# Alternating PSUM output quadrants for the first two block-inverse levels of the gated delta-rule layer, with matching ScalarE and VectorE evacuations

A Trainium2 kernel in raw Bass, reviewed for correctness before it was run.

## The reference

~~~python
import math
import jax, jax.numpy as jnp
from jax import lax
import numpy as np
D_MODEL = 1024
BATCH = 1
SEQ = 1024
DEPTH = 2
N_MIXERS = 4
BLOCK = 128
CONV_K = 4
ROPE_THETA = 10000.0
EPS = 1e-6
LN_EPS = 1e-5
DEEPNORM_ALPHA = (2 * DEPTH) ** 0.25
DEEPNORM_BETA = (8 * DEPTH) ** -0.25
GDN_HEADS = 8
GDN_DK = 128
GDN_DV = 128
GDN_CHUNK = 64
GDN_QK = GDN_HEADS * GDN_DK
GDN_V = GDN_HEADS * GDN_DV
GDN_CONV = 2 * GDN_QK + GDN_V
GDN_IN = GDN_CONV + GDN_V + 2 * GDN_HEADS
SWA_HEADS = 16
SWA_KV_HEADS = 2
SWA_HD = 64
SWA_WINDOW = 128
SWA_Q = SWA_HEADS * SWA_HD
SWA_KV = SWA_KV_HEADS * SWA_HD
SWA_IN = SWA_Q + 2 * SWA_KV + SWA_Q
FOX_HEADS = 16
FOX_HD = 64
FOX_W = FOX_HEADS * FOX_HD
FOX_IN = 4 * FOX_W + FOX_HEADS
MLSTM_HEADS = 8
MLSTM_DQK = 64
MLSTM_DV = 128
MLSTM_CHUNK = 64
MLSTM_QKW = MLSTM_HEADS * MLSTM_DQK
MLSTM_V = MLSTM_HEADS * MLSTM_DV
MLSTM_IN = 2 * MLSTM_QKW + 3 * MLSTM_V + 2 * MLSTM_HEADS
kernel_name = "hybrid_interleaved_gdn_swa_fox_mlstm"
def _n_of(kind):
    return (DEPTH - kind + N_MIXERS - 1) // N_MIXERS
def _rmsnorm(x, g):
    xf = x.astype(jnp.float32)
    y = xf * lax.rsqrt(jnp.mean(xf * xf, axis=-1, keepdims=True) + EPS)
    return (y * g.astype(jnp.float32)).astype(x.dtype)
def _layernorm(x, g, b):
    xf = x.astype(jnp.float32)
    mu = jnp.mean(xf, axis=-1, keepdims=True)
    var = jnp.mean(jnp.square(xf - mu), axis=-1, keepdims=True)
    y = (xf - mu) * lax.rsqrt(var + LN_EPS) * g.astype(jnp.float32) + b.astype(jnp.float32)
    return y.astype(x.dtype)
def _l2norm(x):
    return x * lax.rsqrt(jnp.sum(x * x, axis=-1, keepdims=True) + EPS)
def _causal_conv_silu(x, w):
    ch = x.shape[-1]
    y = lax.conv_general_dilated(
        x, w[:, None, :].astype(x.dtype), window_strides=(1,),
        padding=[(CONV_K - 1, 0)], dimension_numbers=("NWC", "WIO", "NWC"),
        feature_group_count=ch)
    return jax.nn.silu(y)
def _rope(x, pos):
    half = x.shape[-1] // 2
    inv = ROPE_THETA ** (-jnp.arange(half, dtype=jnp.float32) / half)
    ang = pos.astype(jnp.float32)[:, None] * inv[None, :]
    cos = jnp.cos(ang)[None, :, None, :]
    sin = jnp.sin(ang)[None, :, None, :]
    xf = x.astype(jnp.float32)
    x1, x2 = xf[..., :half], xf[..., half:]
    return jnp.concatenate([x1 * cos - x2 * sin, x2 * cos + x1 * sin], axis=-1).astype(x.dtype)
def _chunk_heads(t, n, c, h, d):
    return t.astype(jnp.float32).reshape(t.shape[0], n, c, h, d).transpose(0, 3, 1, 2, 4)
def _chunk_gate(g, n, c):
    return g.reshape(g.shape[0], n, c, g.shape[-1]).transpose(0, 3, 1, 2)
def _unchunk(o):
    n, b, h, c, d = o.shape
    return o.transpose(1, 0, 3, 2, 4).reshape(b, n * c, h, d)
def _gated_deltanet(x, w_in, conv_w, a_log, dt_bias, norm_g, w_out):
    f32 = jnp.float32
    bsz, t_len, _ = x.shape
    H, DK, DV, C = GDN_HEADS, GDN_DK, GDN_DV, GDN_CHUNK
    n = t_len // C
    qkv, z, beta_logit, a_logit = jnp.split(
        x @ w_in, [GDN_CONV, GDN_CONV + GDN_V, GDN_CONV + GDN_V + H], axis=-1)
    qkv = _causal_conv_silu(qkv, conv_w)
    q, k, v = jnp.split(qkv, [GDN_QK, 2 * GDN_QK], axis=-1)
    q = _l2norm(_chunk_heads(q, n, C, H, DK)) * DK ** -0.5
    k = _l2norm(_chunk_heads(k, n, C, H, DK))
    v = _chunk_heads(v, n, C, H, DV)
    beta = _chunk_gate(jax.nn.sigmoid(beta_logit.astype(f32)), n, C)
    g = -jnp.exp(a_log.astype(f32)) * jax.nn.softplus(a_logit.astype(f32) + dt_bias.astype(f32))
    gc = jnp.cumsum(_chunk_gate(g, n, C), axis=-1)
    causal = jnp.tril(jnp.ones((C, C), bool))
    strict = jnp.tril(jnp.ones((C, C), bool), -1)
    decay = jnp.exp(jnp.where(causal, gc[..., :, None] - gc[..., None, :], -jnp.inf))
    kb = k * beta[..., None]
    lmat = jnp.where(strict, jnp.einsum("bhnid,bhnjd->bhnij", kb, k) * decay, 0.0)
    rhs = jnp.concatenate([v * beta[..., None], kb * jnp.exp(gc)[..., None]], axis=-1)
    uw = lax.linalg.triangular_solve(lmat, rhs, left_side=True, lower=True, unit_diagonal=True)
    u, w = uw[..., :DV], uw[..., DV:]
    qk = jnp.where(causal, jnp.einsum("bhnid,bhnjd->bhnij", q, k) * decay, 0.0)
    q_dec = q * jnp.exp(gc)[..., None]
    g_last = gc[..., -1]
    k_dec = k * jnp.exp(g_last[..., None] - gc)[..., None]
    def step(state, xs):
        qk_n, q_n, u_n, w_n, kd_n, gl_n = xs
        v_new = u_n - jnp.einsum("bhcd,bhde->bhce", w_n, state)
        o = jnp.einsum("bhcd,bhde->bhce", q_n, state) + jnp.einsum("bhij,bhje->bhie", qk_n, v_new)
        state = state * jnp.exp(gl_n)[..., None, None] + jnp.einsum("bhcd,bhce->bhde", kd_n, v_new)
        return state, o
    xs = tuple(jnp.moveaxis(a, 2, 0) for a in (qk, q_dec, u, w, k_dec, g_last))
    _, o = lax.scan(step, jnp.zeros((bsz, H, DK, DV), f32), xs)
    o = _rmsnorm(_unchunk(o), norm_g).reshape(bsz, t_len, GDN_V)
    o = o * jax.nn.silu(z.astype(f32))
    return o.astype(x.dtype) @ w_out
def _swa_sinks(x, w_in, sinks, w_out, pos):
    f32 = jnp.float32
    bsz, t_len, _ = x.shape
    H, KVH, HD, W = SWA_HEADS, SWA_KV_HEADS, SWA_HD, SWA_WINDOW
    G = H // KVH
    nb = t_len // W
    q, k, v, z = jnp.split(x @ w_in, [SWA_Q, SWA_Q + SWA_KV, SWA_Q + 2 * SWA_KV], axis=-1)
    q = _rope(q.reshape(bsz, t_len, H, HD), pos)
    k = _rope(k.reshape(bsz, t_len, KVH, HD), pos)
    v = v.reshape(bsz, t_len, KVH, HD)
    qb = q.reshape(bsz, nb, W, KVH, G, HD)
    def with_prev(a):
        ab = a.reshape(bsz, nb, W, KVH, HD)
        prev = jnp.pad(ab, ((0, 0), (1, 0), (0, 0), (0, 0), (0, 0)))[:, :-1]
        return jnp.concatenate([prev, ab], axis=2)
    kb, vb = with_prev(k), with_prev(v)
    s = jnp.einsum("bnqhgd,bnkhd->bnhgqk", qb, kb).astype(f32) * HD ** -0.5
    qi = jnp.arange(W)[:, None]
    kj = jnp.arange(2 * W)[None, :]
    rel = qi + W - kj
    blk = jnp.arange(nb)[:, None, None]
    valid = (rel >= 0) & (rel < W) & (blk * W + kj - W >= 0)
    s = jnp.where(valid[None, :, None, None], s, -jnp.inf)
    sink = jnp.broadcast_to(sinks.astype(f32).reshape(KVH, G)[None, None, :, :, None, None],
                            s.shape[:-1] + (1,))
    p = jax.nn.softmax(jnp.concatenate([s, sink], axis=-1), axis=-1)[..., :-1]
    o = jnp.einsum("bnhgqk,bnkhd->bnqhgd", p.astype(vb.dtype), vb).reshape(bsz, t_len, SWA_Q)
    return (o * jax.nn.silu(z)) @ w_out
def _forgetting_attention(x, w_in, f_bias, q_norm_g, k_norm_g, w_out):
    f32 = jnp.float32
    bsz, t_len, _ = x.shape
    H, HD = FOX_HEADS, FOX_HD
    q, k, v, z, f_logit = jnp.split(x @ w_in, [FOX_W, 2 * FOX_W, 3 * FOX_W, 4 * FOX_W], axis=-1)
    q = _rmsnorm(q.reshape(bsz, t_len, H, HD), q_norm_g)
    k = _rmsnorm(k.reshape(bsz, t_len, H, HD), k_norm_g)
    v = v.reshape(bsz, t_len, H, HD)
    log_f = jax.nn.log_sigmoid(f_logit.astype(f32) + f_bias.astype(f32))
    cum = jnp.cumsum(log_f, axis=1).transpose(0, 2, 1)
    scale = HD ** -0.5
    outs = []
    for nblk in range(t_len // BLOCK):
        lo, hi = nblk * BLOCK, (nblk + 1) * BLOCK
        s = jnp.einsum("bqhd,bkhd->bhqk", q[:, lo:hi], k[:, :hi]).astype(f32) * scale
        bias = cum[:, :, lo:hi, None] - cum[:, :, None, :hi]
        mask = jnp.arange(lo, hi)[:, None] >= jnp.arange(hi)[None, :]
        p = jax.nn.softmax(jnp.where(mask, s + bias, -jnp.inf), axis=-1)
        outs.append(jnp.einsum("bhqk,bkhd->bqhd", p.astype(v.dtype), v[:, :hi]))
    o = jnp.concatenate(outs, axis=1).reshape(bsz, t_len, FOX_W)
    return (o * jax.nn.silu(z)) @ w_out
def _mlstm(x, w_in, conv_w, gate_bias, norm_g, w_out):
    f32 = jnp.float32
    bsz, t_len, _ = x.shape
    H, DQK, DV, C = MLSTM_HEADS, MLSTM_DQK, MLSTM_DV, MLSTM_CHUNK
    n = t_len // C
    qk, v, o_logit, z, gates = jnp.split(
        x @ w_in, [2 * MLSTM_QKW, 2 * MLSTM_QKW + MLSTM_V, 2 * MLSTM_QKW + 2 * MLSTM_V,
                   2 * MLSTM_QKW + 3 * MLSTM_V], axis=-1)
    q, k = jnp.split(_causal_conv_silu(qk, conv_w), 2, axis=-1)
    q = _chunk_heads(q, n, C, H, DQK) * DQK ** -0.5
    k = _chunk_heads(k, n, C, H, DQK)
    v = _chunk_heads(v, n, C, H, DV)
    gates = gates.astype(f32) + gate_bias.astype(f32)
    ig = _chunk_gate(gates[..., :H], n, C)
    lf = jax.nn.log_sigmoid(_chunk_gate(gates[..., H:], n, C))
    b = jnp.cumsum(lf, axis=-1)
    causal = jnp.tril(jnp.ones((C, C), bool))
    d_intra = jnp.where(causal, b[..., :, None] - b[..., None, :] + ig[..., None, :], -jnp.inf)
    m_intra = jnp.max(d_intra, axis=-1)
    qk_s = jnp.einsum("bhnid,bhnjd->bhnij", q, k)
    a_end = b[..., -1:] - b + ig
    m_end = jnp.max(a_end, axis=-1)
    def step(carry, xs):
        c_st, n_st, m_st = carry
        q_n, k_n, v_n, d_n, s_n, mi_n, b_n, ae_n, me_n = xs
        inter = b_n + m_st[..., None]
        m_t = jnp.maximum(inter, mi_n)
        p = s_n * jnp.exp(d_n - m_t[..., None])
        w_inter = jnp.exp(inter - m_t)
        num = w_inter[..., None] * jnp.einsum("bhcd,bhde->bhce", q_n, c_st) + jnp.einsum("bhij,bhje->bhie", p, v_n)
        den = w_inter * jnp.einsum("bhcd,bhd->bhc", q_n, n_st) + jnp.sum(p, axis=-1)
        h = num / jnp.maximum(jnp.abs(den), jnp.exp(-m_t))[..., None]
        m_new = jnp.maximum(b_n[..., -1] + m_st, me_n)
        w_old = jnp.exp(b_n[..., -1] + m_st - m_new)
        w_tok = jnp.exp(ae_n - m_new[..., None])
        c_st = w_old[..., None, None] * c_st + jnp.einsum("bhcd,bhce->bhde", k_n * w_tok[..., None], v_n)
        n_st = w_old[..., None] * n_st + jnp.einsum("bhcd,bhc->bhd", k_n, w_tok)
        return (c_st, n_st, m_new), h
    xs = tuple(jnp.moveaxis(a, 2, 0) for a in (q, k, v, d_intra, qk_s, m_intra, b, a_end, m_end))
    init = (jnp.zeros((bsz, H, DQK, DV), f32), jnp.zeros((bsz, H, DQK), f32), jnp.zeros((bsz, H), f32))
    _, h = lax.scan(step, init, xs)
    h = _rmsnorm(_unchunk(h), norm_g).reshape(bsz, t_len, MLSTM_V)
    h = h * jax.nn.sigmoid(o_logit.astype(f32)) * jax.nn.silu(z.astype(f32))
    return h.astype(x.dtype) @ w_out
def setup_inputs(seed: int = 0) -> dict:
    key = jax.random.key(seed)
    ks = iter(jax.random.split(key, 32))
    def nrm(shape, scale):
        return scale * jax.random.normal(next(ks), shape, jnp.float32)
    na, nb, nc, nd = (_n_of(m) for m in range(N_MIXERS))
    x = nrm((BATCH, SEQ, D_MODEL), 1.0)
    a_w_in = nrm((na, D_MODEL, GDN_IN), D_MODEL ** -0.5)
    a_conv = nrm((na, CONV_K, GDN_CONV), CONV_K ** -0.5)
    a_a_log = jnp.log(jax.random.uniform(next(ks), (na, GDN_HEADS), jnp.float32, 1.0, 16.0))
    dt = jnp.exp(jax.random.uniform(next(ks), (na, GDN_HEADS), jnp.float32, math.log(1e-3), math.log(1e-1)))
    a_dt_bias = dt + jnp.log(-jnp.expm1(-dt))
    a_norm_g = 1.0 + nrm((na, GDN_DV), 0.02)
    a_w_out = nrm((na, GDN_V, D_MODEL), GDN_V ** -0.5 * DEEPNORM_BETA)
    b_w_in = nrm((nb, D_MODEL, SWA_IN), D_MODEL ** -0.5)
    b_sinks = nrm((nb, SWA_HEADS), 0.5)
    b_w_out = nrm((nb, SWA_Q, D_MODEL), SWA_Q ** -0.5 * DEEPNORM_BETA)
    c_w_in = nrm((nc, D_MODEL, FOX_IN), D_MODEL ** -0.5)
    c_f_bias = 2.0 + nrm((nc, FOX_HEADS), 0.5)
    c_q_norm = 1.0 + nrm((nc, FOX_HD), 0.02)
    c_k_norm = 1.0 + nrm((nc, FOX_HD), 0.02)
    c_w_out = nrm((nc, FOX_W, D_MODEL), FOX_W ** -0.5 * DEEPNORM_BETA)
    d_w_in = nrm((nd, D_MODEL, MLSTM_IN), D_MODEL ** -0.5)
    d_conv = nrm((nd, CONV_K, 2 * MLSTM_QKW), CONV_K ** -0.5)
    d_gate_bias = jnp.concatenate([nrm((nd, MLSTM_HEADS), 0.1), 3.0 + nrm((nd, MLSTM_HEADS), 0.5)], axis=-1)
    d_norm_g = 1.0 + nrm((nd, MLSTM_DV), 0.02)
    d_w_out = nrm((nd, MLSTM_V, D_MODEL), MLSTM_V ** -0.5 * DEEPNORM_BETA)
    ln_g = 1.0 + nrm((DEPTH, D_MODEL), 0.02)
    ln_b = nrm((DEPTH, D_MODEL), 0.02)
    return {"x": x,
            "a_w_in": a_w_in, "a_conv": a_conv, "a_a_log": a_a_log, "a_dt_bias": a_dt_bias,
            "a_norm_g": a_norm_g, "a_w_out": a_w_out,
            "b_w_in": b_w_in, "b_sinks": b_sinks, "b_w_out": b_w_out,
            "c_w_in": c_w_in, "c_f_bias": c_f_bias, "c_q_norm": c_q_norm, "c_k_norm": c_k_norm,
            "c_w_out": c_w_out,
            "d_w_in": d_w_in, "d_conv": d_conv, "d_gate_bias": d_gate_bias, "d_norm_g": d_norm_g,
            "d_w_out": d_w_out,
            "ln_g": ln_g, "ln_b": ln_b}
def reference(x, a_w_in, a_conv, a_a_log, a_dt_bias, a_norm_g, a_w_out,
              b_w_in, b_sinks, b_w_out,
              c_w_in, c_f_bias, c_q_norm, c_k_norm, c_w_out,
              d_w_in, d_conv, d_gate_bias, d_norm_g, d_w_out,
              ln_g, ln_b):
    pos = jnp.arange(x.shape[1], dtype=jnp.int32)
    for i in range(DEPTH):
        kind, j = i % N_MIXERS, i // N_MIXERS
        if kind == 0:
            y = _gated_deltanet(x, a_w_in[j], a_conv[j], a_a_log[j], a_dt_bias[j], a_norm_g[j], a_w_out[j])
        elif kind == 1:
            y = _swa_sinks(x, b_w_in[j], b_sinks[j], b_w_out[j], pos)
        elif kind == 2:
            y = _forgetting_attention(x, c_w_in[j], c_f_bias[j], c_q_norm[j], c_k_norm[j], c_w_out[j])
        else:
            y = _mlstm(x, d_w_in[j], d_conv[j], d_gate_bias[j], d_norm_g[j], d_w_out[j])
        x = _layernorm(DEEPNORM_ALPHA * x + y, ln_g[i], ln_b[i])
    return x
_drawn_inputs = setup_inputs
def setup_inputs(seed=0):
    import zlib
    import numpy as np
    out = dict(_drawn_inputs(seed))
    spreads = {}
    factors = {'a_norm_g': 23.321, 'b_sinks': 33.478}
    for name, (base, spread) in spreads.items():
        noise = np.random.default_rng([zlib.crc32(name.encode()), seed]).standard_normal(out[name].shape)
        drawn = base * np.exp(spread * noise) if base else spread * noise
        out[name] = __import__('jax').numpy.asarray(drawn.astype(out[name].dtype))
    for name, factor in factors.items():
        out[name] = (out[name] * factor).astype(out[name].dtype)
    return out
~~~

## The kernel before

This version passed the check below.

Parts that the change does not touch are left out, as marked.

~~~python
from contextlib import ExitStack
import numpy as np
import concourse.bass as bass
from concourse import mybir
F32 = mybir.dt.float32
F32R = mybir.dt.float32r
I32 = mybir.dt.int32
ALU = mybir.AluOpType
ACT = mybir.ActivationFunctionType
P = 128
SEQ = 1024
DM = 1024
NT = SEQ // P
NK = DM // P
HALF = 512
ALPHA = float(4 ** 0.25)
EPS = 1e-6
LN_EPS = 1e-5
NEG = -1e30
GH = 8
CONV_K = 4
QKV_TILES = 3 * GH
TILES = QKV_TILES + GH
GDN_IN = 4112
GATE_COL = 128 * TILES
QKV_GROUPS = 2 * QKV_TILES
SH = 16
HD = 64
KVH = 2
SWA_Z0 = 1280
SCALE = HD ** -0.5
UNITS = SH // 4 * NT
WR = 9
SLICES = 2 * NK
TOKEN_BANKS = (0, 1, 6, 7)
BAND = 5
WIDE = 32 * BAND
GATE_BANK, VALUE_BANK = 0, 5
TURN_BANKS = [(2, 3 if n < 2 * NT else 5)[n % 2] for n in range(3 * NT - 3)] + [5, 5, 6]
PAIRS = UNITS // 2
PASSES = 3
GROUP = NK * PASSES
STEP = 3
SCORE_BANKS = (5, 6, 7, 5)
SPAN = 6 * GROUP
STEPS = [("ABC"[i], c) for c in range(NT) for i in range(3)]
AT_PE = {"TQ": [0.574],
# ... lines 48 to 53 left out
AT_ACT = {"TQ": [0.5875],
# ... lines 55 to 62 left out
AT_DVE = {"TK": [0.9413],
# ... lines 64 to 74 left out
LATE_TURN = [-0.0756, -0.075, 0.1862, 0.163, 0.1672, 0.1091, 0.0694, 0.0478]
LATE_SCAN = [0.1686, 0.15, 0.1458, 0.1, 0.0569, 0.05, 0.0231, 0.0232]
TURN_KINDS = ("TK", "SC", "M", "AQ", "D")
LAG_ACT = {"end": 0.091, "piece": 5.77, "weights": 1.355, "fetch": 1.975}
LAG_DVE = {"piece": 2.083, "low": 4.408}
INPUT_GATE_BANKS = (1, 4)
MASK_AT = 11
FETCH_AT, HIGH_AT, NEXT_AT = 4, 10, 13
FIRST = 2 * GROUP + 7 * STEP
GATE_FROM = 18
GATE_SPLIT = 10
EARLY_LOGITS = 20
OUT_BANKS = (0, 2, 4, 0, 2, 0, 2, 0)
EARLY, EARLY_OUT = (3, 3), (3, 3)
OUT_SLOT = ((0, 1, 2, 0, 1, 0, 1, 3), (0, 1, 0, 1, 0, 1, 0, 1))
# ... lines 90 to 96 left out
APPLIED = [8 * c + 2 * j + b for c in range(2) for b in range(2) for j in range(4)]
APPLY_AT = {4: (0, 2), 5: (4,), 6: (6,), 8: (1, 3), 9: (5, 7), 12: (8, 10), 13: (12,), 14: (14,)}
ZG_SLOT = (0, 1, 2, 3, 4, 0, 2, 2, 4, 3, 0, 2, 1, 4, 5, 5)
# ... lines 100 to 106 left out
def slices_before(n, refill):
# ... lines 108 to 111 left out
    return range(WR, SLICES) if n == refill else ()
def plan(at, lag):
    events = []
    for g in range(2 * TILES):
# ... lines 116 to 131 left out
    for h in range(-1, GH):
        for kind, places in at.items():
            for i, place in enumerate(places):
                if h < 0 and kind != "R":
# ... lines 136 to 141 left out
PE_PLAN, ACT_PLAN, DVE_PLAN = plan(AT_PE, {}), plan(AT_ACT, LAG_ACT), plan(AT_DVE, LAG_DVE)
# ... lines 143 to 150 left out
def hybrid_trunk(nc, x, a_w_in, a_conv, a_a_log, a_dt_bias, a_norm_g, a_w_out, b_w_in, b_sinks, b_w_out,
# ... lines 152 to 155 left out
    blocks_in = nc.dram_tensor("blocks_in", [2, NT * 4, 32, 32], F32).ap()
    gc_rows = nc.dram_tensor("gc_rows", [16, HALF], F32).ap()
    gc_heads = gc_rows.rearrange("(h a) (c j) -> h (a c) j", a=2, c=4)
    blocks_out = nc.dram_tensor("blocks_out", [2, NT * 4, 32, 32], F32).ap()
    v_rows_out = nc.dram_tensor("v_rows_out", [NT, P, P], F32).ap()
    v_turn = nc.dram_tensor("v_turn", [2, P, SEQ], F32).ap()
    ctx = ExitStack()
    with ctx:
        def sem(name):
            return ctx.enter_context(nc.semaphore(name))
        taken = [0]
        def sbuf(stack, name, shape, dt=F32):
            taken[0] += -(-4 * int(np.prod(shape[1:])) // 32) * 32
            return stack.enter_context(nc.sbuf_tensor(name, shape, dt))
        ps = ctx.enter_context(nc.psum_tensor("ps", [P, 8, HALF], F32))
# ... lines 171 to 176 left out
        qT, kT, k_dec, v_tok, aT, nT = [None] * 3, [None] * 3, [None] * 2, [None] * 2, [None] * 2, [None] * 2
        def ring_buffers(slots, odd):
            for i in slots:
                qT[i] = sbuf(st, f"qT{i}", [P, SEQ])
                kT[i] = sbuf(st, f"kT{i}", [P, SEQ])
            nT[odd] = sbuf(st, f"nT{odd}", [P, NT, P])
        def chunk_buffers(odd):
            k_dec[odd] = sbuf(st, f"k_dec{odd}", [P, NT, P])
            v_tok[odd] = sbuf(st, f"v_tok{odd}", [P, 4, NT, 32])
            aT[odd] = sbuf(st, f"aT{odd}", [P, NT, P])
        ring_buffers((1,), 1)
        chunk_buffers(1)
# ... lines 189 to 221 left out
        low_cols = [tok[:, 5, HALF:SEQ], qT[2][:, HALF:SEQ]]
        xr, uT = [[rows[i // 6].rearrange("p (c j) -> p c j", c=NT) for i in range(GH)] for rows in (low_rows, low_cols)]
        st.close()
        taken[0] = 0
# ... lines 226 to 368 left out
        s_lv = sem("s_lv")
        s_ut = sem("s_ut")
        s_xl = sem("s_xl")
        s_ks = sem("s_ks")
        s_qs = sem("s_qs")
# ... lines 374 to 388 left out
        L = []
# ... lines 390 to 652 left out
        def _(pe):
# ... lines 654 to 722 left out
            g_all = sc["g"][:, :, :].rearrange("p h c -> p (h c)")
            pe.matmul(ps[:, 3, 256:320], tri, g_all, start=True, stop=True)
            pe.matmul(ps[:, 3, 320:384], tri[:, P - 1:P].broadcast_to([P, P]), g_all,
                      start=True, stop=True).then_inc(s_gc, 1)
            for q in range(3 * STEP, FIRST - 2 * GROUP, STEP):
                project(2, q)
            pe.wait_ge(s_gd, 5)
            pe.transpose(ps[0:64, 3, 384:512], sc["gc"][:, :, :].rearrange("p h c -> p (h c)"), ident[:, :])\
              .then_inc(s_gc, 1)
            def turn_q(h):
                pe.wait_ge(s_silu, 6 * h + 2)
                if h >= 1:
                    pe.wait_ge(s_m, NT * h)
                if h >= 2:
                    pe.wait_ge(s_ut, 2 * (h - 1))
                turn(qT[h % 3], (7, 5), s_tq)
            def turn_k(h):
                pe.wait_ge(s_silu, 6 * h + 4)
                if h >= 2:
                    pe.wait_ge(s_xl, 2 * (h - 1))
                pe.wait_ge(s_sq, NT * h + 4)
                turn(kT[h % 3], (6, 7), s_tk)
            def turn(src, banks, done):
                for i in range(2):
                    for c in range(4):
                        mm = pe.transpose(ps[:, banks[i], c * P:(c + 1) * P],
                                          src[:, (4 * i + c) * P:(4 * i + c + 1) * P], ident[:, :])
                    mm.then_inc(done, 1)
            def scores(h, pair):
                if pair == 0:
                    pe.wait_ge(s_sq, NT * (h + 1))
                elif pair == 1:
                    pe.wait_ge(s_kd, 2 * h + 1)
                    pe.wait_ge(s_sk, NT * h + 4)
                elif pair == 2:
                    pe.wait_ge(s_kd, 2 * h + 2)
                    pe.wait_ge(s_sk, NT * (h + 1))
                else:
                    pe.wait_ge(s_m, NT * h + 2)
                for i in range(2):
                    cut = slice((2 * pair + i) * P, (2 * pair + i + 1) * P)
                    at = 2 * P * i
                    pe.matmul(ps[:, SCORE_BANKS[pair], at:at + P], kT[h % 3][:, cut], kT[h % 3][:, cut],
                              start=True, stop=True)
                    mm = pe.matmul(ps[:, SCORE_BANKS[pair], at + P:at + 2 * P], kT[h % 3][:, cut], qT[h % 3][:, cut],
                                   start=True, stop=True)
                mm.then_inc(s_kk, 1)
            def level(h, i):
                n = nT[h % 2]
                x = xT[h % 2]
                if i == 0:
                    pe.wait_ge(s_xr, h + 1)
                    pe.wait_ge(s_m, NT * min(h + 2, GH))
                    if h >= 1:
                        pe.wait_ge(s_otev, 2 * h)
                elif i == 1:
                    pe.wait_ge(s_ut, 2 * h + 1)
                elif i == 2:
                    pe.wait_ge(s_xl, 2 * h + 1)
                else:
                    pe.wait_ge(s_ut, 2 * h + 2)
                for c in range(NT):
                    if i == 0:
                        for a in (0, 64):
                            b = a + 32
                            mm = pe.matmul(ps[b:b + 32, 5, 32 * c:32 * c + 32], n[a:a + 32, c, b:b + 32],
                                           xr[h][a:a + 32, c, 0:32], start=True, stop=True)
                    elif i == 1:
                        for a in (0, 64):
                            b = a + 32
                            mm = pe.matmul(ps[a:a + 32, 6, 32 * c:32 * c + 32], uT[h][b:b + 32, c, 0:32],
                                           x[b:b + 32, c, b:b + 32], start=True, stop=True)
                        mm = pe.matmul(ps[32:64, 6, 32 * c:32 * c + 32], x[32:64, c, 32:64], uT[h][32:64, c, 0:32],
                                       start=True, stop=True)
                    elif i == 2:
                        at = 64 - 64 * (c % 2)
                        mm = pe.matmul(ps[at:at + 64, 5, 64 * c:64 * c + 64], n[0:64, c, 64:128],
                                       xr[h][0:64, c, 0:64], start=True, stop=True)
                    else:
                        at = 64 * (c % 2)
                        mm = pe.matmul(ps[at:at + 64, 6, 64 * c:64 * c + 64], uT[h][64:128, c, 0:64],
                                       x[64:128, c, 64:128], start=True, stop=True)
                mm.then_inc(s_lv, 1)
            def with_state(h, c):
                if c == 0:
                    return
                cut = slice(c * P, (c + 1) * P)
                pe.wait_ge(s_state, 7 * h + c)
                pe.matmul(ps[:, 2, 0:P], kT[h % 3][:, cut], state[:, :], start=True, stop=True).then_inc(s_ks, 1)
                pe.matmul(ps[:, 4, P:2 * P], qT[h % 3][:, cut], state[:, :], start=True, stop=True).then_inc(s_qs, 1)
            def solve(h, c):
                if c == 0:
                    pe.wait_ge(s_xl, 2 * h + 2)
                    pe.wait_ge(s_vs, h + 1)
                    rhs = v_tok[h % 2][:, :, 0, :]
                else:
                    pe.wait_ge(s_resid, 7 * h + c)
                    rhs = resid[:, :].rearrange("p (a i) -> p a i", a=4)
                if NT * h + c > 0:
                    pe.wait_ge(s_o, NT * h + c)
                pe.matmul(ps[:, 3, 0:P].rearrange("p (a i) -> p a i", a=4), xT[h % 2][:, c, :], rhs,
                          start=True, stop=True).then_inc(s_y, 1)
            def update(h, c):
                pe.wait_ge(s_vnew, NT * h + c + 1)
                if 7 * h + min(c, 7) > 0 and c < NT:
                    pe.wait_ge(s_oq, 7 * h + c)
                if c < NT - 1:
                    pe.matmul(ps[:, 4, 0:P], k_dec[h % 2][:, c, :], v_new[:, :], start=True, stop=True)\
                      .then_inc(s_su, 1)
                pe.matmul(ps[:, 3, P:2 * P], aT[h % 2][:, c, :], v_new[:, :], start=True, stop=True)\
                  .then_inc(s_av, 1)
            def transpose_out(h):
                pe.wait_ge(s_oscaled, h + 1)
                pe.wait_ge(s_m, NT * min(h + 3, GH))
                if h:
                    pe.wait_ge(s_otev, 2 * h)
                for b in range(2):
                    for c in range(4):
                        mm = pe.transpose(ps[:, (7, 5)[b], c * P:(c + 1) * P], o_tok[:, 4 * b + c, :], ident[:, :])
                    mm.then_inc(s_ot, 1)
            def out_step(i, t, k):
                for half in range(2):
                    for j in range(PASSES):
                        lhs = (act_hi, act_hi, act_lo)[j]
                        rhs = wo[i][j % 2][k]
                        mm = pe.matmul(ps[:, OUT_BANKS[t] + half, :], lhs[:, k, t * P:(t + 1) * P],
                                       rhs[:, HALF * half:HALF * (half + 1)],
                                       start=(k == 0 and j == 0), stop=(k == NK - 1 and j == PASSES - 1))
                if k == NK - 1:
                    mm.then_inc(L[i]["y"], 1)
            def out_last(i):
                for half in range(2):
                    for k in range(NK):
                        for j in range(PASSES):
                            lhs = (act_hi, act_hi, act_lo)[j]
                            rhs = wo[i][j % 2][k]
                            mm = pe.matmul(ps[:, OUT_BANKS[NT - 1] + half, :], lhs[:, k, (NT - 1) * P:NT * P],
                                           rhs[:, HALF * half:HALF * (half + 1)],
# ... lines 861 to 968 left out
            def logits(v):
# ... lines 970 to 974 left out
                for b in range(2):
                    for a in range(4):
                        at = n * P + 32 * a
                        for e in range(2):
                            r = 64 * e
                            mm = pe.matmul(ps[32 * a:32 * a + 32, 1 + 2 * x + e, 256 * b:256 * b + WIDE],
                                           bT[r:r + 64, 4 * c + 2 * b + x, at:at + 32], kd[r:r + 64, c, at:at + WIDE],
                                           start=True, stop=True)
                mm.then_inc(s_s, 1)
            last = 2 * NT - 1
# ... lines 985 to 1064 left out
        def _(act):
# ... lines 1066 to 1074 left out
            def high(w):
                act.wait_ge(s_wraw, 16 * (w + 2))
                if w >= 1:
                    act.wait_ge(*((s_gates, 2) if w == 1 else (s_group, 2 * w - 2)))
                act.activation(w_hi[w % 2][:, :, :], w_raw[:, :, :], ACT.Copy).then_inc(s_whi, 1)
            fetch(-1)
            act.wait_ge(s_const, 4)
            act.activation(w_hi[1][:, :, 32:P], w_raw[:, :, 32:P], ACT.Copy)
            for n in range(2 * NT):
                if n == 2:
                    act.wait_ge(s_wraw, 16)
                    act.activation(w_hi[1][:, :, 0:16], w_raw[:, :, 0:16], ACT.Copy).then_inc(s_whi, 1)
                if n == FETCH_AT:
                    fetch(0)
# ... lines 1089 to 1094 left out
                act.activation(act_hi[:, 4 * b:4 * b + 4, t * P:(t + 1) * P],
                               ps[:, 4 + n % 4, :].rearrange("p (k q) -> p k q", k=4), ACT.Copy).then_inc(s_xhi, 1)
            def gates_out(b):
                act.wait_ge(s_gates, b + 1)
                act.activation(gates[:, HALF * b:HALF * (b + 1)], ps[0:32, INPUT_GATE_BANKS[b], :], ACT.Copy)\
                   .then_inc(s_gev, 1)
            def evacuate(g):
# ... lines 1102 to 1113 left out
                if b:
                    act.wait_ge(s_evac, g)
                    act.activation(xs[:, 1, 0:CONV_K - 1], xs[:, 0, HALF:HALF + CONV_K - 1], ACT.Copy)\
                       .then_inc(s_halo, 1)
                if g == 0:
# ... lines 1119 to 1121 left out
                tile = channel_tile(g // 2)
                act.activation(conv[b], ps[:, b, :], ACT.Copy, scale=convw[:, CONV_K - 1, tile:tile + 1])
                act.activation(xs[:, b, CONV_K - 1:], ps[:, b, :], ACT.Copy).then_inc(s_evac, 1)
            def gate_tanh(g):
                act.wait_ge(s_tap, g + 1)
# ... lines 1127 to 1160 left out
            def high_out(i, k):
                if i == 0:
                    if k < NK - 1:
                        act.wait_ge(s_slice, k + 1)
                    else:
                        act.wait_ge(s_group, 2 * TILES)
                    act.wait_ge(s_gated, 2 * (k + 1))
                else:
                    act.wait_ge(z_slice, min(k + 1, NK - 1))
                    if k == NK - 1:
                        act.wait_ge(z_group, 2 * NK)
                    act.wait_ge(s_bg, 8 if k < 4 else 9 + k)
                act.activation(act_hi[:, k, :], (tok, bT)[i][:, k, :], ACT.Copy).then_inc(L[i]["ohi"], 1)
            def high_wo(i, k):
                act.wait_ge(L[i]["wr"][OUT_SLOT[i][k]], 16 * OUT_SLOT[i][:k + 1].count(OUT_SLOT[i][k]))
                if k == 6 and i == 0:
                    act.wait_ge(s_group, 2 * TILES)
                elif k == 1 and i == 1:
                    act.wait_ge(z_t, PAIRS)
                elif k == 2 and i == 1:
                    act.wait_ge(s_s, UNITS)
                elif k == 3 and i == 1:
                    act.wait_ge(s_pv, PAIRS)
                act.activation(wo[i][0][k][:, :], out_raw[i][OUT_SLOT[i][k]], ACT.Copy).then_inc(L[i]["wohi"], 1)
            for kind, a, b in ACT_PLAN:
                h, r = a, a
                if kind == "WO":
                    high_out(0, a)
                elif kind == "WW":
                    high_wo(0, a)
                elif kind == "end" and a > 1:
                    evacuate(a)
                elif kind == "piece" and 1 < a < QKV_GROUPS and b == CONV_K - 2:
                    gate_tanh(a)
                elif kind == "weights":
                    if a > 1:
                        high(a)
                elif kind == "fetch" and a > 2:
                    fetch(a)
                elif kind == "TQ":
                    sums(h, (7, 5), "ssq", s_tq, s_sq)
                elif kind == "TK":
                    act.wait_ge(s_kd, 2 * h + 1)
                    sums(h, (6, 7), "ssk", s_kd, s_sk)
                elif kind == "R":
                    if h >= 0:
                        act.wait_ge(s_of, h + 1)
                        act.activation(sc["sso"][:, h, :], sc["sso"][:, h, :], ACT.Sqrt).then_inc(s_fs, 1)
                    if h + 1 < GH:
                        act.wait_ge(s_ak, h + 2)
                        act.activation(sc["rk"][:, h + 1, :], sc["rk"][:, h + 1, :], ACT.Sqrt).then_inc(s_rk, 1)
                elif kind == "OT":
                    for q in range(2):
                        act.wait_ge(s_ot, 2 * h + q + 1)
                        act.activation(tok[:, h, HALF * q:HALF * (q + 1)], ps[:, (7, 5)[q], :], ACT.Copy)\
                           .then_inc(s_otev, 1)
                elif kind == "D":
                    act.wait_ge(s_mask, h + 1)
                    for c in range(NT):
                        act.activation(decay[:, c, :], decay[:, c, :], ACT.Exp, bias=sc["ngc"][:, h, c:c + 1])\
                           .then_inc(s_dt, 1)
                elif kind == "L" and b == 0:
                    act.wait_ge(s_lv, 4 * r + 1)
                    src = ps[:, 5, 0:256].rearrange("p (c j) -> p c j", c=NT)
                    act.activation(uT[r][32:64, :, 0:32], src[32:64], ACT.Copy)
                    act.activation(uT[r][96:128, :, 0:32], src[96:128], ACT.Copy).then_inc(s_ut, 1)
                elif kind == "L" and b == 2:
                    act.wait_ge(s_lv, 4 * r + 3)
                    for odd in range(2):
                        at = 64 - 64 * odd
                        copied = act.activation(uT[r][64:128, odd:NT:2, :],
                                                ps[at:at + 64, 5, :].rearrange("p (c j) -> p c j", c=NT)[:, odd:NT:2, :],
                                                ACT.Copy)
                    copied.then_inc(s_ut, 1)
                elif kind == "QS" and b >= 1:
                    act.wait_ge(s_qs, 7 * r + b)
                    act.activation(q_state[:, :], ps[:, 4, P:2 * P], ACT.Copy, scale=sc["exp"][:, r, b:b + 1])\
                       .then_inc(s_oq, 1)
                elif kind == "VN":
                    act.wait_ge(s_y, NT * r + b + 1)
                    act.activation(v_new[:, :], ps[:, 3, 0:P], ACT.Copy, scale=sc["cj"][:, r, b:b + 1])\
                       .then_inc(s_vnew, 1)
                elif kind == "SO":
                    squares(r, b)
            def out_stage(i):
                s = L[i]
                for k in range(NK):
                    if i == 1 and k >= EARLY[i]:
                        high_wo(i, k)
                    if k >= EARLY_OUT[i]:
                        high_out(i, k)
                    if i == 0 and k >= EARLY[i]:
                        high_wo(i, k)
                def high_x(t):
                    for b in range(2):
                        n = 2 * t + b
                        act.wait_ge(s["xtr"], n + 1)
                        act.activation(act_hi[:, 4 * b:4 * b + 4, t * P:(t + 1) * P],
                                       ps[:, 4 + (n + 2) % 4, :].rearrange("p (k q) -> p k q", k=4), ACT.Copy)\
                           .then_inc(s["xhi"], 1)
                for t in range(NT):
                    if i == 0 and t in (5, 7):
                        b = t // 2 - 2
                        act.wait_ge(q_kvraw, 16 * (b + 1))
                        act.activation(kv_hi[:, 4 * b:4 * b + 4, :], kv_raw[:, :, :], ACT.Copy).then_inc(q_kvhi, 1)
                    act.wait_ge(s["st"], t + 1)
                    act.activation(mv[:, t % 2, 3:4], mv[:, t % 2, 2:3], ACT.Sqrt).then_inc(s["sqrt"], 1)
                    if i == 0 and t >= 1:
                        high_x(t - 1)
                if i == 0:
                    high_x(NT - 1)
            out_stage(0)
            def high_gate(j):
                act.wait_ge(z_rawd, 16 * (j + 1))
                if j >= 2:
                    act.wait_ge(z_group, 2 * (j - 1))
                act.activation(z_hi[j % 2][:, :, :], z_raw[:, :, :], ACT.Copy).then_inc(z_his, 1)
            def high_slice(n):
                act.wait_ge(q_raw[n % 2], 16 * (n // 2 + 1))
                if n >= WR:
                    act.wait_ge(q_slice, n - WR + 1)
                act.activation(ws_hi[:, n % WR, :], ws_raw[:, n % 2, :], ACT.Copy).then_inc(q_hi, 1)
            def exponentials(v):
                k, x, c, n = unit(v)
                act.wait_ge(s_neg, v + 1)
                if v >= 4:
                    act.wait_ge(s_pt, v - 3)
                for i in range(4):
                    ins = act.activation(logit[k % 2][x][:, i, :], unit_logits(x)[:, i, 0:WIDE + 1], ACT.Exp,
                                         bias=sm["neg"][:, k % 2, x, i:i + 1],
                                         accum_out=sm["sum"][:, k % 2, x, i:i + 1])
                ins.then_inc(s_e, 1)
            for n in range(3 * NT):
# ... lines 1294 to 1298 left out
                if bl == 0:
                    act.wait_ge(q_rope, n + 1)
                    act.activation(vv[:, t, :], ps[:, TOKEN_BANKS[n % 4], P:2 * P], ACT.Copy).then_inc(q_val, 1)
                if n == EARLY_LOGITS:
                    act.wait_ge(q_c, 17)
# ... lines 1304 to 1308 left out
                if bl == 0:
                    act.activation(kd[:, :, (t + 1) * P:(t + 2) * P],
                                   ps[:, TURN_BANKS[n], 0:256].rearrange("p (a q) -> p a q", a=2), ACT.Copy)\
                       .then_inc(q_tev, 1)
                else:
                    act.activation(bT[:, 4 * (bl - 1):4 * bl, t * P:(t + 1) * P],
                                   ps[:, TURN_BANKS[n], :].rearrange("p (a q) -> p a q", a=4), ACT.Copy, scale=SCALE)\
                       .then_inc(q_tev, 1)
            def last_rows(k):
                c, n = k // NT, k % NT
                act.wait_ge(s_pv, k + 1)
                act.activation(bT[:, 4 * c:4 * c + 4, n * P + 96:(n + 1) * P],
                               ps[:, last_rows_bank(k), 0:P].rearrange("p (t q) -> p t q", t=4),
                               ACT.Copy, scale=0.5).then_inc(s_ob3, 1)
            def tanh_gate(g):
                act.wait_ge(z_group, g + 1)
# ... lines 1325 to 1348 left out
        def _(dve):
# ... lines 1350 to 1491 left out
                elif i == 1 and k == 1:
                    dve.wait_ge(s_pt, UNITS)
                elif i == 1 and k == 2:
                    dve.wait_ge(s_pv, PAIRS)
                if k >= NK - 2:
                    dve.wait_ge((s_gated, s_bg)[i], (2 * GH, PAIRS)[i])
                dve.tensor_tensor(wo[i][1][k][:, :], out_raw[i][OUT_SLOT[i][k]], wo[i][0][k][:, :].bitcast(F32),
                                  ALU.subtract)\
                   .then_inc(L[i]["wolo"], 1)
            for kind, a, b in DVE_PLAN:
                h, r = a, a
                if kind == "WO":
                    low_out(0, a)
                elif kind == "WW":
                    low_wo(0, a)
                elif kind == "piece" and a > 1:
                    piece(a, b)
                elif kind == "low":
                    if a > 1:
                        low(a)
                elif kind == "TK":
                    if h >= 2:
                        dve.wait_ge(s_av, NT * (h - 1))
                    for i in range(2):
                        dve.wait_ge(s_tk, 2 * h + i + 1)
                        dve.tensor_tensor(k_dec[h % 2][:, 4 * i:4 * i + 4, :],
                                          ps[:, 6 + i, :].rearrange("p (c q) -> p c q", c=4),
                                          sc["kdec"][:, h, 4 * i:4 * i + 4].unsqueeze(2).broadcast_to([P, 4, P]),
                                          ALU.mult).then_inc(s_kd, 1)
                elif kind == "SC":
                    scalars(h)
                elif kind == "M":
                    matrices(h, b)
                elif kind == "VT":
                    dve.wait_ge(s_silu, 6 * h + 6)
                    if h >= 2:
                        dve.wait_ge(s_av, NT * (h - 1))
                    dve.transpose(v_tok[h % 2][:, :, :, :], vT[:, :].rearrange("p (c b j) -> p b c j", c=NT, b=4))\
                       .then_inc(s_vblock, 1)
                elif kind == "AQ":
                    dve.wait_ge(s_sq, NT * (h + 1))
                    own.next(dve.tensor_scalar(sc["aq"][:, h, :], sc["ssq"][:, h, :], EPS, P * EPS,
                                               ALU.add, ALU.mult))
                elif kind == "R" and h >= 0:
                    dve.wait_ge(s_sso, NT * (h + 1))
                    own.wait()
                    dve.scalar_tensor_tensor(sc["sso"][:, h, :], sc["sso"][:, h, :], 1.0 / P,
                                             sc["aq"][:, h, :], ALU.mult, ALU.add).then_inc(s_of, 1)
                elif kind == "OS":
                    dve.wait_ge(s_fs, h + 1)
                    dve.reciprocal(sc["aq"][:, h, :], sc["sso"][:, h, :]).then_inc(s_orec, 1)
                elif kind == "X":
                    dve.wait_ge(s_xt, 64 * (r + 1))
                    if r >= 1:
                        dve.wait_ge(s_lv, 4 * r)
                    x = xT[r % 2]
                    dve.memset(xr[r][0:32, :, 32:64], 0.0)
                    dve.transpose(xr[r][0:32, :, 0:32], x[0:32, :, 0:32])
                    dve.transpose(xr[r][32:64, :, 32:64], x[32:64, :, 32:64])
                    dve.transpose(xr[r][64:96, :, 0:32], x[64:96, :, 64:96]).then_inc(s_xr, 1)
                elif kind == "L" and b == 1:
                    x = xT[r % 2]
                    dve.wait_ge(s_lv, 4 * r + 2)
                    src = ps[:, 6, 0:256].rearrange("p (c j) -> p c j", c=NT)
                    dve.tensor_copy(x[0:32, :, 32:64], src[0:32])
                    dve.tensor_copy(x[64:96, :, 96:128], src[64:96])
                    dve.tensor_copy(xr[r][32:64, :, 0:32], src[32:64]).then_inc(s_xl, 1)
                elif kind == "L" and b == 3:
                    dve.wait_ge(s_lv, 4 * r + 4)
                    for odd in range(2):
                        at = 64 * odd
                        copied = dve.tensor_copy(xT[r % 2][0:64, odd:NT:2, 64:128],
                                                 ps[at:at + 64, 6, :].rearrange("p (c j) -> p c j", c=NT)[:, odd:NT:2, :])
                    copied.then_inc(s_xl, 1)
                elif kind == "RE" and b >= 1:
                    dve.wait_ge(s_ks, 7 * r + b)
                    if b == 1:
                        dve.wait_ge(s_vs, r + 1)
                    dve.scalar_tensor_tensor(resid[:, :].rearrange("p (a i) -> p a i", a=4),
                                             ps[:, 2, 0:P].rearrange("p (a i) -> p a i", a=4), sc["nexp"][:, r, b:b + 1],
                                             v_tok[r % 2][:, :, b, :], ALU.mult, ALU.add).then_inc(s_resid, 1)
                elif kind == "ST" and b < NT - 1:
                    dve.wait_ge(s_su, 7 * r + b + 1)
                    if b == 0:
                        dve.tensor_copy(state[:, :], ps[:, 4, 0:P]).then_inc(s_state, 1)
                    else:
                        dve.wait_ge(s_state, 7 * r + b)
                        dve.scalar_tensor_tensor(state[:, :], state[:, :], sc["elast"][:, r, b:b + 1],
                                                 ps[:, 4, 0:P], ALU.mult, ALU.add).then_inc(s_state, 1)
                elif kind == "OA":
                    dve.wait_ge(s_av, NT * r + b + 1)
                    if b == 0:
                        if r >= 1:
                            dve.wait_ge(s_ot, 2 * r)
                        dve.tensor_copy(o_tok[:, 0, :], ps[:, 3, P:2 * P]).then_inc(s_o, 1)
                    else:
                        dve.wait_ge(s_oq, 7 * r + b)
                        dve.tensor_tensor(o_tok[:, b, :], ps[:, 3, P:2 * P], q_state[:, :], ALU.add)\
                           .then_inc(s_o, 1)
            def apply_gate(g):
                j, b = g // 2, g % 2
                done = NT * (j // 4) + 4 * b + 4
                dve.wait_ge(s_ob, done)
                dve.wait_ge(s_ob3, done)
                dve.wait_ge(z_t, g + 1)
                half = slice(HALF * b, HALF * (b + 1))
                dve.tensor_tensor(bT[:, j, half], zg[:, ZG_SLOT[g], :], bT[:, j, half], ALU.mult).then_inc(s_bg, 1)
            def out_stage(i):
                s = L[i]
                own = Link(dve, s["dve"])
                for k in range(NK):
                    if i == 1 and k >= EARLY[i]:
                        low_wo(i, k)
                    if k >= EARLY_OUT[i]:
                        low_out(i, k)
                    if i == 0 and k >= EARLY[i]:
                        low_wo(i, k)
                    if i == 1 and k >= EARLY[i] and APPLIED[13 - EARLY[i] + k:]:
                        apply_gate(APPLIED[13 - EARLY[i] + k])
                def low_x(t):
                    for b in range(2):
                        n = 2 * t + b
                        dve.wait_ge(s["xhi"], n + 1)
                        cut = (slice(None), slice(4 * b, 4 * b + 4), slice(t * P, (t + 1) * P))
                        dve.tensor_tensor(act_lo[cut], ps[:, 4 + (n + 2) % 4, :].rearrange("p (k q) -> p k q", k=4),
                                          act_hi[cut].bitcast(F32), ALU.subtract).then_inc(s["xlo"], 1)
                dve.wait_ge(s["params"], 32)
                for t in range(NT):
                    if i == 0 and t in (5, 7):
                        b = t // 2 - 2
                        dve.wait_ge(q_kvhi, b + 1)
# ... lines 1623 to 1667 left out
            def biased(v):
# ... lines 1669 to 1683 left out
                dve.tensor_reduce(sm["neg"][:, k % 2, x, :], keys[:, :, 0:WIDE + 1], mybir.AxisListType.X, ALU.max,
                                  negate=True).then_inc(s_neg, 1)
            dve.wait_ge(q_small, 48)
            for n in range(3 * NT):
# ... lines 1688 to 1698 left out
                bank = TOKEN_BANKS[n % 4]
                src = ps[:, bank, 0:w].rearrange("p (h d) -> p h d", h=heads)
                a = rot[:, 0, 0:w].rearrange("p (h d) -> p h d", h=heads)
                b = rot[:, 1, 0:w].rearrange("p (h d) -> p h d", h=heads)
# ... lines 1703 to 1705 left out
                if n:
                    dve.wait_ge(q_rope, n)
                own.next(dve.tensor_tensor(a, src, cs, ALU.mult))
                own.next(dve.tensor_tensor(b[:, :, 0:HD // 2], src[:, :, HD // 2:HD], lo_sin, ALU.mult))
                own.next(dve.tensor_tensor(b[:, :, HD // 2:HD], src[:, :, 0:HD // 2], hi_sin, ALU.mult))
                own.wait()
                if bl == 0:
# ... lines 1713 to 1780 left out
_INS = ["x", "a_w_in", "a_conv", "a_a_log", "a_dt_bias", "a_norm_g", "a_w_out", "b_w_in", "b_sinks", "b_w_out",
# ... lines 1782 to 1789 left out
def kernel(**inputs):
# ... lines 1791 to 1796 left out
    for name, a in named:
        arrays[f"in_{name}"] = a
        args.append(nc.dram_tensor(f"in_{name}", a.shape, mybir.dt.from_np(a.dtype), kind="ExternalInput").ap())
    args.append(nc.dram_tensor("out_0", (1, SEQ, DM), F32, kind="ExternalOutput").ap())
# ... lines 1801 to 1804 left out
~~~

## The change

The 32-wide steps of the triangular inverse wrote every chunk's product to the same column tiles of the PE array. The change sends odd chunks to other 32-partition quadrants of the same PSUM bank, so that consecutive small matmuls land on different array tiles and can overlap, as levels 2 and 3 already do with their 64-wide halves. The copies out of banks 5 and 6 are split by chunk parity, so each result still reaches the same place in `uT`, `xT` and `xr`.

~~~diff
--- before.py
+++ after.py
@@ -784,17 +784,20 @@
                 for c in range(NT):
                     if i == 0:
                         for a in (0, 64):
                             b = a + 32
-                            mm = pe.matmul(ps[b:b + 32, 5, 32 * c:32 * c + 32], n[a:a + 32, c, b:b + 32],
+                            to = a + 32 - 32 * (c % 2)
+                            mm = pe.matmul(ps[to:to + 32, 5, 32 * c:32 * c + 32], n[a:a + 32, c, b:b + 32],
                                            xr[h][a:a + 32, c, 0:32], start=True, stop=True)
                     elif i == 1:
                         for a in (0, 64):
                             b = a + 32
-                            mm = pe.matmul(ps[a:a + 32, 6, 32 * c:32 * c + 32], uT[h][b:b + 32, c, 0:32],
+                            to = (64 if c % 2 else 0) if a == 0 else (0 if c % 2 else 64)
+                            mm = pe.matmul(ps[to:to + 32, 6, 32 * c:32 * c + 32], uT[h][b:b + 32, c, 0:32],
                                            x[b:b + 32, c, b:b + 32], start=True, stop=True)
-                        mm = pe.matmul(ps[32:64, 6, 32 * c:32 * c + 32], x[32:64, c, 32:64], uT[h][32:64, c, 0:32],
-                                       start=True, stop=True)
+                        to = 96 if c % 2 else 32
+                        mm = pe.matmul(ps[to:to + 32, 6, 32 * c:32 * c + 32], x[32:64, c, 32:64],
+                                       uT[h][32:64, c, 0:32], start=True, stop=True)
                     elif i == 2:
                         at = 64 - 64 * (c % 2)
                         mm = pe.matmul(ps[at:at + 64, 5, 64 * c:64 * c + 64], n[0:64, c, 64:128],
                                        xr[h][0:64, c, 0:64], start=True, stop=True)
@@ -1221,10 +1224,14 @@
                            .then_inc(s_dt, 1)
                 elif kind == "L" and b == 0:
                     act.wait_ge(s_lv, 4 * r + 1)
                     src = ps[:, 5, 0:256].rearrange("p (c j) -> p c j", c=NT)
-                    act.activation(uT[r][32:64, :, 0:32], src[32:64], ACT.Copy)
-                    act.activation(uT[r][96:128, :, 0:32], src[96:128], ACT.Copy).then_inc(s_ut, 1)
+                    for odd in range(2):
+                        for a in (0, 64):
+                            at = a + 32 - 32 * odd
+                            copied = act.activation(uT[r][a + 32:a + 64, odd:NT:2, 0:32], src[at:at + 32, odd:NT:2, :],
+                                                    ACT.Copy)
+                    copied.then_inc(s_ut, 1)
                 elif kind == "L" and b == 2:
                     act.wait_ge(s_lv, 4 * r + 3)
                     for odd in range(2):
                         at = 64 - 64 * odd
@@ -1552,11 +1559,14 @@
                 elif kind == "L" and b == 1:
                     x = xT[r % 2]
                     dve.wait_ge(s_lv, 4 * r + 2)
                     src = ps[:, 6, 0:256].rearrange("p (c j) -> p c j", c=NT)
-                    dve.tensor_copy(x[0:32, :, 32:64], src[0:32])
-                    dve.tensor_copy(x[64:96, :, 96:128], src[64:96])
-                    dve.tensor_copy(xr[r][32:64, :, 0:32], src[32:64]).then_inc(s_xl, 1)
+                    for odd in range(2):
+                        at = 64 * odd
+                        dve.tensor_copy(x[0:32, odd:NT:2, 32:64], src[at:at + 32, odd:NT:2, :])
+                        dve.tensor_copy(x[64:96, odd:NT:2, 96:128], src[64 - at:96 - at, odd:NT:2, :])
+                        copied = dve.tensor_copy(xr[r][32:64, odd:NT:2, 0:32], src[at + 32:at + 64, odd:NT:2, :])
+                    copied.then_inc(s_xl, 1)
                 elif kind == "L" and b == 3:
                     dve.wait_ge(s_lv, 4 * r + 4)
                     for odd in range(2):
                         at = 64 * odd
~~~

## The check

The check is the build for the chip, then a run in the instruction-level simulator with its race detector on. The run must end, and the outputs must be finite and agree with the reference within bounds. The ways it can end:

A. it passes
B. a data race: two accesses to the same memory (SBUF, PSUM or DRAM) that nothing orders, a PSUM bank conflict among them
C. a semaphore race: a wait that different increments can meet, or an increment or clear that is not ordered with a wait and can change what the wait sees
D. deadlock or hang: instructions wait on each other for ever, whether the build finds the cycle, the simulator stops, or the run times out
E. NaN or inf turns up in an output or on the way
F. wrong values: finite, but they differ from the reference by more than the check allows
G. a read of memory that was never written or still holds another tile's data, or an access out of bounds
H. the build refuses the kernel: no space, an operand or instruction that the hardware rules do not allow, or a check of the builder such as low-precision accumulation
I. the chip stops the program with an error

## The review, before the run

**Level 0 addresses.** PE writes `to = a + 32 - 32 * (c % 2)`. Even chunks go to partitions 32 and 96, odd chunks to 0 and 64. ACT reads `at = a + 32 - 32 * odd` over `odd:NT:2` and writes `uT[r][a + 32:a + 64, odd:NT:2, 0:32]`. All four (a, parity) pairs match, and each side is [32, 4, 32].

**Level 1 addresses.**
- Even chunks: a=0 to 0, a=64 to 64, third product to 32.
- Odd chunks: a=0 to 64, a=64 to 0, third product to 96.
- DVE with `at = 64 * odd` reads 0/64, then `64 - at` = 64/0, then `at + 32` = 32/96, into `x[0:32]`, `x[64:96]` and `xr[32:64]`. All six match.

**Uninitialised reads.** Each copy covers exactly the quadrant and chunks of its parity that PE wrote. Nothing reads the unwritten columns of the other parity.

**Semaphores.** `s_lv` still rises once per level. `s_ut` and `s_xl` still rise once per copy group, on the last instruction of an in-order engine. The targets `4 * r + 1`, `2 * h + 1` and `2 * h + 2` are unchanged, so there is no new deadlock or ambiguous wait.

**Bank 5, now all four quadrants.** The other users fill all partitions.
- Scores are drained through `s_m >= NT * min(h + 2, GH)`.
- The output transpose is drained through `s_otev >= 2 * h`.
- Level 2 of the previous head is drained because level 3 waited for `s_ut >= 2 * h + 2`.
- `turn_q` waits for `s_ut` of the older head.
- The new quadrants therefore inherit guards that already covered whole-bank users.

**Bank 6, now also quadrant 3.** Score pair 1 is covered by `s_m`, and `turn_k` by its `s_xl` wait and by the `s_kd` and `s_sk` waits in `scores`. Level 3 of the previous head already used every quadrant and is followed by `s_xl` in `solve`. Within the head, level 1 follows `s_ut` and level 3 follows the DVE copies through `s_xl`, ACT and `s_ut`.

**Operand rules.** All starts are 0, 32, 64 or 96 with 32 partitions. Copies that shift partitions and step by `odd:NT:2` already exist in levels 2 and 3. DVE copies have one tensor input, so no two inputs start in different quadrants.

**Written-bits.** Every product is a single `start=True, stop=True` matmul. Clearing bits in a quadrant leaves earlier chunks' data in place, and nothing accumulates.

**Numerics.** The arithmetic is the same; only the placement changes.

**Least trusted place: level 1 in bank 6.** The row tile follows the `lhsT` partitions, and the column tile follows the output. Before, row tile 32 wrote quadrants 0 and 1, and row tile 96 wrote quadrant 2.

Now the sequence (row to quadrant) is 32→0, 96→2, 32→1, then 32→2, 96→0, 32→3. Quadrants 0 and 2 of one bank therefore receive writes from both row tiles, with one to three matmuls between and no semaphore.

The Trainium skill's PSUM page says two TensorE writes from different row tiles of one tiling mode into one bank and quadrant raise a collision. It reports an error at four or more fp32 columns per matmul, and these write 32. The TensorE page says small tiles start about 4 ns apart, so the second and fourth matmuls could overlap on silicon.

Level 0 avoids this: row 0 keeps quadrants 0 and 1, and row 64 keeps 2 and 3. Levels 2 and 3 each use one row tile, and `logits` sends its two row tiles to different banks.

The columns are disjoint and matmuls complete in program order, so values and address-level ordering are right. The open question is whether the simulator's race detector models row-tile conflicts within PE. Nothing shown says it does. The old level 0 already put two row tiles into one bank, in different quadrants, and passed.

Chances: A 56%, B 34%, C 1%, D 1%, E 1%, F 2%, G 1%, H 2%, I 2%.

Forecast: A

## The result

The version failed with a data race.

~~~text
PsumBankConflict: PSUM bank conflict (core 0): PE WRITE(ps) and the earlier PE WRITE(ps) both use PSUM bank 6, partitions 64-95, and nothing orders them: the earlier instruction is PE instruction #553 and engine PE is only synchronized with PE instructions through #548. PSUM collision: two Tensor Engine matmuls from different row tiles (stationary operands at SBUF partitions 96 and 32, tiling mode 32x32) write the same PSUM bank quadrant (partitions 64-95 and 64-95) without ordering. The PE array runs different row tiles of one tiling mode concurrently; on trn2 this is NRT error 1004 (PSUM_COLLISION) at 4 or more fp32 columns per matmul and silently wrong sums at 1-2 columns. Order the two with a semaphore wait, or put them on different banks. (neuron-cc's scheduler fences such pairs, in a pass concourse does not run; Tile serializes the accesses to each PSUM bank.)
Prior Instruction I-2362 :  PE Matmult out=[dt.float32@ps_set+265216:[[4096, 32], [1, 32]]] in=[dt.float32@xT0_set+98400:[[1024, 32], [1, 32]], dt.float32@tok_set+792064:[[8192, 32], [1, 32]]] start_tensor_calc=True stop_tensor_calc=True tile_size=(32, 32) tile_position=(96, 64) 
Current Instruction I-2364 :  PE Matmult out=[dt.float32@ps_set+265248:[[4096, 32], [1, 32]]] in=[dt.float32@xT0_set+32928:[[1024, 32], [1, 32]], dt.float32@tok_set+267840:[[8192, 32], [1, 32]]] start_tensor_calc=True stop_tensor_calc=True tile_size=(32, 32) tile_position=(32, 64) 
~~~

## The repair

A later version passed the same check. Against the failing version:

~~~diff
--- before.py
+++ after.py
@@ -785,24 +785,22 @@
                     if i == 0:
                         for a in (0, 64):
                             b = a + 32
                             to = a + 32 - 32 * (c % 2)
                             mm = pe.matmul(ps[to:to + 32, 5, 32 * c:32 * c + 32], n[a:a + 32, c, b:b + 32],
                                            xr[h][a:a + 32, c, 0:32], start=True, stop=True)
                     elif i == 1:
                         for a in (0, 64):
                             b = a + 32
-                            to = (64 if c % 2 else 0) if a == 0 else (0 if c % 2 else 64)
-                            mm = pe.matmul(ps[to:to + 32, 6, 32 * c:32 * c + 32], uT[h][b:b + 32, c, 0:32],
+                            mm = pe.matmul(ps[a:a + 32, 6, 32 * c:32 * c + 32], uT[h][b:b + 32, c, 0:32],
                                            x[b:b + 32, c, b:b + 32], start=True, stop=True)
-                        to = 96 if c % 2 else 32
-                        mm = pe.matmul(ps[to:to + 32, 6, 32 * c:32 * c + 32], x[32:64, c, 32:64],
-                                       uT[h][32:64, c, 0:32], start=True, stop=True)
+                        mm = pe.matmul(ps[32:64, 6, 32 * c:32 * c + 32], x[32:64, c, 32:64], uT[h][32:64, c, 0:32],
+                                       start=True, stop=True)
                     elif i == 2:
                         at = 64 - 64 * (c % 2)
                         mm = pe.matmul(ps[at:at + 64, 5, 64 * c:64 * c + 64], n[0:64, c, 64:128],
                                        xr[h][0:64, c, 0:64], start=True, stop=True)
                     else:
                         at = 64 * (c % 2)
                         mm = pe.matmul(ps[at:at + 64, 6, 64 * c:64 * c + 64], uT[h][64:128, c, 0:64],
                                        x[64:128, c, 64:128], start=True, stop=True)
                 mm.then_inc(s_lv, 1)
@@ -1554,24 +1552,21 @@
                     x = xT[r % 2]
                     dve.memset(xr[r][0:32, :, 32:64], 0.0)
                     dve.transpose(xr[r][0:32, :, 0:32], x[0:32, :, 0:32])
                     dve.transpose(xr[r][32:64, :, 32:64], x[32:64, :, 32:64])
                     dve.transpose(xr[r][64:96, :, 0:32], x[64:96, :, 64:96]).then_inc(s_xr, 1)
                 elif kind == "L" and b == 1:
                     x = xT[r % 2]
                     dve.wait_ge(s_lv, 4 * r + 2)
                     src = ps[:, 6, 0:256].rearrange("p (c j) -> p c j", c=NT)
-                    for odd in range(2):
-                        at = 64 * odd
-                        dve.tensor_copy(x[0:32, odd:NT:2, 32:64], src[at:at + 32, odd:NT:2, :])
-                        dve.tensor_copy(x[64:96, odd:NT:2, 96:128], src[64 - at:96 - at, odd:NT:2, :])
-                        copied = dve.tensor_copy(xr[r][32:64, odd:NT:2, 0:32], src[at + 32:at + 64, odd:NT:2, :])
-                    copied.then_inc(s_xl, 1)
+                    dve.tensor_copy(x[0:32, :, 32:64], src[0:32])
+                    dve.tensor_copy(x[64:96, :, 96:128], src[64:96])
+                    dve.tensor_copy(xr[r][32:64, :, 0:32], src[32:64]).then_inc(s_xl, 1)
                 elif kind == "L" and b == 3:
                     dve.wait_ge(s_lv, 4 * r + 4)
                     for odd in range(2):
                         at = 64 * odd
                         copied = dve.tensor_copy(xT[r % 2][0:64, odd:NT:2, 64:128],
                                                  ps[at:at + 64, 6, :].rearrange("p (c j) -> p c j", c=NT)[:, odd:NT:2, :])
                     copied.then_inc(s_xl, 1)
                 elif kind == "RE" and b >= 1:
                     dve.wait_ge(s_ks, 7 * r + b)
~~~

## Which parts matter

Each of these was run through the same check:

- only the part of the repair at lines 794 to 799 (from `to = (64 if c % 2 else 0) if a == 0 else (0 if c % 2 else 64)`) of the failing version: gave wrong values ("output 0 (1, 1024, 1024): relative error 8.499e-01 (under 2e-2 is asked for); farthest at (0, 206, 45): -3.4157485961914062 for 3.6386308670043945")
- only the part of the repair at lines 1563 to 1568 (from `for odd in range(2):`) of the failing version: failed with a data race, as before

## Why

The fault is in level 1 of the block inverse, in these lines:

`to = (64 if c % 2 else 0) if a == 0 else (0 if c % 2 else 64)`
`mm = pe.matmul(ps[to:to + 32, 6, 32 * c:32 * c + 32], uT[h][b:b + 32, c, 0:32], ...)`

The stationary operand's start partition fixes the row tile, so `b` gives 32 for `a == 0` and 96 for `a == 64`. The output's start partition fixes the column tile, and all of level 1 writes bank 6. Before the change, row tile 32 wrote quadrants 0 and 1 and row tile 96 wrote quadrant 2, for every chunk. After it, the order, as row tile → first output partition, is:

- even c: 32→0, 96→64, 32→32
- odd c: 32→64, 96→0, 32→96

Quadrants 0 and 2 of bank 6 now take writes from both row tiles. The level has one wait, `pe.wait_ge(s_ut, 2 * h + 1)`, ahead of its c loop. Nothing inside the loop orders one matmul against another.

The message is the first such pair. With 4096 fp32 elements of `ps` per partition, 265216 = 64·4096 + 6·512, which is partition 64, bank 6, column 0, so c = 0. 265248 is 32 columns later, so c = 1. The operand `xT0` agrees: 98400 = 96·1024 + 96 is row 96 of chunk 0, and 32928 = 32·1024 + 128 + 32 is row 32 of chunk 1. The prior instruction is therefore the `a == 64` product of c = 0, at tile position (96, 64). The current one is the `a == 0` product of c = 1, at (32, 64). One matmul stands between them, the third product of c = 0. PE's synchronisation reaches only #548, and the earlier write is #553.

The part at lines 794 to 799 removes the conflict. It puts the outputs back at `a:a + 32` and `32:64` for every chunk, so within level 1 each quadrant is written from one row tile only. This is a cure: no conflicting pair remains in the level.

The part at lines 1563 to 1568 has nothing to do with the race. Run alone, it left the race as before. It is still needed, because the copies must match the layout. With only the matmuls restored, the parity copies read odd chunks from the wrong places. `x[0:32]` took partitions 64 to 95, `x[64:96]` took 0 to 31, and `xr[r][32:64]` took 96 to 127. Level 1 no longer writes that last quadrant, so the copy found whatever earlier bank 6 work had left there. That run gave finite but wrong values, with relative error 8.499e-01.

The level 0 change stayed in the passing version, as did its split ScalarE copies. There row tile 0 alternates between quadrants 1 and 0, and row tile 64 between 3 and 2, so the two row tiles never share a quadrant. Alternating quadrants is not the fault; crossing them between row tiles is.

The evidence does not settle whether level 1 could keep some alternation. Row tile 32 confined to quadrants 0 and 1, with row tile 96 alternating between 2 and 3, would meet the same rule (not run). Nor does it show what speed the level 0 change gained.

## On a chip

It would very likely do harm on a chip. The Trainium skill's page "PSUM — Partial Sum Buffer" reports, as measured, that two TensorE writes from different row tiles of one tiling mode into one bank and quadrant raise error 1004 at four or more fp32 columns per matmul, and these write 32. Nothing shown ran this kernel on a chip, so whether this pair overlaps in time there is not settled.

## The review in hindsight

The review found the cause and chose another letter. It worked out the sequence "32→0, 96→2, 32→1, then 32→2, 96→0, 32→3", named level 1 in bank 6 as the least trusted place, and gave the rule and the column threshold. It then forecast A at 56% against B at 34%.

The step that went wrong is "The open question is whether the simulator's race detector models row-tile conflicts within PE. Nothing shown says it does." Silence about the detector was taken as grounds for a pass, although the list of outcomes names a PSUM bank conflict under data races.

The support offered, "The old level 0 already put two row tiles into one bank, in different quadrants, and passed", does not bear on the case, since the rule the review had just given is about one bank and one quadrant. Disjoint columns and program order did not help either, because the rule goes by bank and quadrant.

The code pointed the other way. The old level 1 kept one row tile per quadrant, levels 2 and 3 alternate quadrants with a single row tile, and `logits` separates its two row tiles by bank through `1 + 2 * x + e`.

## What to carry to other kernels

When small matmuls are moved to other PSUM quadrants, list for each bank and quadrant the row tiles, meaning the stationary operands' start partitions, that write it between two waits that prove the earlier matmuls complete. If two different row tiles of one tiling mode appear, order the pair with a wait or an explicit drain, or move one of the two to another bank or, as the repair did, to another quadrant; disjoint columns and program order on one engine do not excuse it. The retained level 0, which alternates quadrants but gives each row tile its own set, passed this check; that does not settle its safety on a chip, since the page cited above also quotes the vendor as saying that different row tiles cannot access the same PSUM bank at the same time. When such a layout is undone, undo the copies that read it in the same edit, or the values go wrong.
